# Two-layer adaptive-norm backbone with differential attention, Fourier and gMLP mixing

A Trainium2 kernel in Tile, and a series of changes to it. Each change is traced through the code, then its result is given.

The kernel runs two layers over 1152 tokens held as nine 128-token tiles, with the modulated activations kept transposed in three `H` tiles of 384 tokens, each split into a high and a low float32r part. Per layer, PE interleaves the unit projections with attention, then the gMLP and Fourier branches run, and `out_proj` multiplies the mixed features by `w_out`, adds the residual, normalizes, and in layer 0 writes the next layer's `H` tiles through `make_h`. PSUM is shared by two tags: `S` with two slots of three banks and `mm` with two slots of one bank. SBUF slots are reused heavily: `H2` holds activations during projection and the `wo2` weights during `out_proj`, and `V`, `K` and `A` pass between attention, Fourier tables and output weights. Semaphores come from the tracked reads and writes of each tile, and a slot passes on only when every access of its old tile is done.

## The inputs

The reference program's inputs, by name, type and shape:

~~~text
x_prompt: float32 [1, 128, 1024]
x_sample: float32 [1, 1024, 1024]
c: float32 [1, 1024]
cache_k: float32 [1, 2, 4, 128, 128]
cache_v: float32 [1, 2, 4, 128, 128]
c_ctx: float32 [1024]
w_ada: float32 [2, 1024, 3072]
b_ada: float32 [2, 3072]
w_in: float32 [2, 1024, 3328]
w_out: float32 [2, 1024, 1024]
lam_q1: float32 [2, 64]
lam_k1: float32 [2, 64]
lam_q2: float32 [2, 64]
lam_k2: float32 [2, 64]
subln_w: float32 [2, 128]
fourier_w: float32 [2, 4, 64, 64]
gmlp_ws: float32 [2, 4, 128, 128]
gmlp_bs: float32 [2, 4, 128]
ln_g: float32 [2, 1024]
ln_b: float32 [2, 1024]
~~~

## The kernel

This version passes the check below. Parts that the changes do not touch are left out, as marked.

~~~python
import math
from contextlib import ExitStack
import numpy as np
import concourse.bass as bass
import concourse.tile as tile
from concourse import mybir
from concourse._compat import with_exitstack
F32 = mybir.dt.float32
F32R = mybir.dt.float32r
AF = mybir.ActivationFunctionType
ALU = mybir.AluOpType
AX = mybir.AxisListType
D = 1024
L = 2
H = 4
SEQ_S = 1024
SEQ_P = 128
NT = 9
TOK = 1152
CH = 384
KT = 8
ALPHA = (2.0 * L) ** 0.25
LN_EPS = 1e-5
RMS_EPS = 1e-5
LAM_INIT = [0.8 - 0.6 * math.exp(-0.3 * l) for l in range(L)]
SWAP = [k ^ 16 for k in range(32)]
PACE = 2
SHARE = [1, 1, 1, 1]
EARLY, LATE = 200, 0
MODS_POOL = (1, 5)
MHEAD = 2
MFILL = 500
TAIL = 4
START_X = (1, 2, 0, 1, 1, 1, 1, 2)
START_W = (0, 0, 1, 2, 0, 0, 0, 0)
H_POOL = ()
AFF = 3
NACT = ()
NEARLY = 6
FILL = [1500, 1500, 1700, 3000]
U_Q, U_K, U_V, U_G, U_F, U_GF, U_U, U_VM, U_GM = 0, 4, 8, 12, 16, 18, 20, 22, 24
X_TAGS = {"wr": ("wraw", "woraw", "wada", "tabr", "mr", "ba"), "z": ("zz", "sh", "gt", "vT", "gmt", "gmg", "fot", "vs", "bd", "pqp", "ws", "kc", "vc", "Pp", "modacc"), "Q": ("Q", "bdr", "wsr", "h32"),
          "sq": ("sq", "wft", "dftp", "msq", "bds", "cb")}
X_BUFS = {"wr": 2, "z": 3, "Q": 2, "sq": 3, "X": 2}
X_TAGS = {n: t for t, names in X_TAGS.items() for n in names}
def f(ap):
    return ap.bitcast(F32)
@with_exitstack
def backbone_step(ctx, tc, xs, xp, cT, w_ada, b_ada, w_in, w_out, ckT, cv, lamv, wf, wsT, bsT,
                  ln_g, ln_b, cst, rope, dft, y_s, y_p, new_k, new_v):
    nc = tc.nc
    pe, dve, act, pool, sp = nc.tensor, nc.vector, nc.scalar, nc.gpsimd, nc.sync
    cp = ctx.enter_context(tc.tile_pool(name="cp", bufs=1))
    hp = ctx.enter_context(tc.tile_pool(name="hp", bufs=1))
    wp = ctx.enter_context(tc.tile_pool(name="wp", bufs=3))
    bp = ctx.enter_context(tc.tile_pool(name="bp", bufs=1))
    st = ctx.enter_context(tc.tile_pool(name="st", bufs=4))
    ps = ctx.enter_context(tc.tile_pool(name="ps", bufs=1, space=bass.MemoryType.PSUM))
    dr = ctx.enter_context(tc.tile_pool(name="dr", bufs=1, space=bass.MemoryType.DRAM))
    def psS(shape=(128, 3, 512), name="S"):
        return ps.tile(list(shape), F32, name=name, tag="S", bufs=2)
    def psM(shape=(128, 512), name="mm"):
        return ps.tile(list(shape), F32, name=name, tag="mm", bufs=2)
    def tW(shape, name="w", dt=F32R):
        return wp.tile(list(shape), dt, name=name, tag="W", bufs=3)
    def tX(shape, name="x", dt=F32):
        tag = X_TAGS.get(name, "X")
        return wp.tile(list(shape), dt, name=name, tag=tag, bufs=X_BUFS[tag])
    def tB(tag, shape, name, dt=F32R):
        return bp.tile(list(shape), dt, name=name, tag=tag, bufs=2)
    def tR(shape=(128, TOK), name="r", dt=F32):
        return bp.tile(list(shape), dt, name=name, tag="R", bufs=3)
    def tP(shape=(128, TOK), name="p", dt=F32):
        return bp.tile(list(shape), dt, name=name, tag="P", bufs=3)
    def tA(shape=(128, 2, NT, 256), name="a", dt=F32R):
        return bp.tile(list(shape), dt, name=name, tag="A", bufs=1)
    def small(shape, name, bufs=3, dt=F32):
        return st.tile(list(shape), dt, name=name, tag=name, bufs=bufs)
    cs = cp.tile([128, 256], F32, name="cs")
    sp.dma_start(cs, cst[:, 0:256])
    ident, onesm = cs[:, 0:128], cs[:, 128:256]
    rp = cp.tile([128, 2, SEQ_S], F32, name="rp")
    epsr = cp.tile([128, 1], F32, name="epsr")
    halfn = cp.tile([128, 1], F32, name="halfn")
    dve.memset(epsr, RMS_EPS)
    dve.memset(halfn, -0.5)
    sel2 = cp.tile([128, 2, 2], F32, name="sel2")
# ... lines 88 to 90 left out
    csil = cp.tile([128, KT, 2], F32, name="csil")
    cb = tX([128, 34], "cb")
    modT = [cp.tile([128, 2, KT, 2], F32, name=f"modT{l}") for l in range(L)]
    gate_d = dr.tile([L, 2, D], F32, name="gate_d")
    x1_d = [dr.tile([128, D], F32, name=f"x1_{t}") for t in range(NT)]
    mix_d = [dr.tile([128, NT, 6, 128], F32, name=f"mix_{l}") for l in range(L)]
    neglam = cp.tile([128, L], F32, name="neglam")
    subs = cp.tile([128, L], F32, name="subs")
    def silu_c():
        sp.dma_start(cb, cT)
        c_in = cb[:, 0:16]
        e = tX([128, KT * 2], "gt")
        t = act.activation(e, c_in, AF.Tanh, scale=0.5)
        with tc.issue_after(t.ins):
            act.preload_act_table_set("natural_log_exp_and_others")
        dve.tensor_scalar(e, e, 0.5, 0.5, op0=ALU.mult, op1=ALU.add)
        c2 = csil.rearrange("p k c -> p (k c)")
        dve.tensor_tensor(c2, c_in, e, op=ALU.mult)
    def small_consts():
        lt = tB("K", [128, 512], "lamt", F32)
        sp.dma_start(lt, lamv.partition_broadcast(128))
        pr = tB("V", [128, 256], "lamp", F32)
        dve.tensor_tensor(pr, lt[:, 0:256], lt[:, 256:512], op=ALU.mult)
        s = tX([128, 4], "gt")
        dve.tensor_reduce(s, pr.rearrange("p (a d) -> p a d", a=4), axis=AX.X, op=ALU.add)
        act.activation(s, s, AF.Exp)
        for l in range(L):
            dve.scalar_tensor_tensor(neglam[:, l:l + 1], s[:, L + l:L + l + 1], -LAM_INIT[l], s[:, l:l + 1],
                                     op0=ALU.add, op1=ALU.subtract)
            dve.tensor_scalar(subs[:, l:l + 1], cb[:, 32 + l:33 + l], -0.5 * (1.0 - LAM_INIT[l]), None, op0=ALU.mult)
    def mods_bias(l, part):
        ba = tX([2, D], "ba")
        sp.dma_start(ba, b_ada[l, part * D:(part + 1) * D].partition_broadcast(2))
        return ba
    def mods_finish(l, part, acc, ba):
        for n in range(2):
            dve.tensor_tensor(ba[:, n * 512:(n + 1) * 512], acc[n], ba[:, n * 512:(n + 1) * 512], op=ALU.add)
        if part == 2:
            sp.dma_start(gate_d[l], ba)
            return
        pt = psM((128, KT, 2), "modt")
        for kt in range(KT):
            pe.transpose(pt[:, kt, :], ba[:, kt * 128:(kt + 1) * 128], ident[0:2, 0:2])
        if part == 1:
            dve.tensor_scalar(modT[l][:, 1], pt, 1.0, None, op0=ALU.add)
        else:
            dve.tensor_copy(modT[l][:, 0], pt)
    def mods(l, part):
        acc = [tX([128, D], "macc") for _ in range(2)]
        for kt in range(KT):
            w = tX([128, D], "wada")
            sp.dma_start(w, w_ada[l, kt * 128:(kt + 1) * 128, part * D:(part + 1) * D])
            for c in range(2):
                k = csil[:, kt, c:c + 1]
                if kt == 0:
                    dve.tensor_scalar(acc[c], w, k, None, op0=ALU.mult)
                elif c == 1 and kt in MODS_POOL:
                    act.activation(w, w, AF.Copy, scale=k)
                    pool.tensor_tensor(acc[c], acc[c], w, op=ALU.add)
                else:
                    dve.scalar_tensor_tensor(acc[c], w, k, acc[c], op0=ALU.mult, op1=ALU.add)
            yield 1000
        ba = mods_bias(l, part)
        mres = psS((2, 2, 512), "mres")
        for n in range(2):
            for c in range(2):
                pe.matmul(mres[:, n], lhsT=sel2[:, c], rhs=acc[c][:, n * 512:(n + 1) * 512], start=c == 0, stop=c == 1)
        mods_finish(l, part, [mres[:, n] for n in range(2)], ba)
        yield 1000
    def norm_stats(src, parts=2):
        bs = small([128, 4, 6], "bns", 2)[:, :parts]
        for i in range(parts):
            dve.bn_stats(bs[:, i], src[:, i * D // parts:(i + 1) * D // parts])
        mv = small([128, 2], "mv")
        dve.bn_aggr(mv, bs)
        rs = small([128, 2], "rs")
        dve.tensor_scalar(rs[:, 0:1], mv[:, 1:2], LN_EPS, None, op0=ALU.add)
        pool.tensor_tensor(rs[:, 1:2], rs[:, 0:1], halfn, op=ALU.pow)
        return mv[:, 0:1], rs[:, 1:2]
    def normalize(dst, src, on_act=False):
        mu, rstd = norm_stats(src)
        if on_act:
            nb = small([128, 1], "nb")
            dve.scalar_tensor_tensor(nb, mu, -1.0, rstd, op0=ALU.mult, op1=ALU.mult)
            act.activation(dst, src, AF.Identity, bias=nb, scale=rstd)
        else:
            dve.tensor_scalar(dst, src, mu, rstd, op0=ALU.subtract, op1=ALU.mult)
    def load_x0(t):
        if t in (5, 6, 8):
            xn = tX((128, D), "x0") if t == 5 else tB("K" if t == 6 else "V", (128, D), "x0", F32)
        else:
            xn = (tR if t % 2 else tP)((128, D), "x0")
        sp.dma_start(xn, xp if t == 8 else xs[t * 128:(t + 1) * 128])
        return xn
    Hc = {}
    def new_h(c):
        Hc[c] = hp.tile([128, 2, KT, CH], F32R, name=f"H{c}", tag=f"H{c}", bufs=1)
    def make_h(l, t, xn):
        cnd = 1 if t == 8 else 0
        c, o = t // 3, (t % 3) * 128
        for half in range(2):
            ks = slice(half * 4, half * 4 + 4)
            h32 = tX([128, 4, 128], "h32")
            pt = psS((128, 4, 128), "xt")
            for j in range(4):
                kt = half * 4 + j
                pe.transpose(pt[:, j, :], xn[:, kt * 128:(kt + 1) * 128], ident)
            for j in range(4):
                kt = half * 4 + j
                sc, sh = modT[l][:, 1, kt, cnd:cnd + 1], modT[l][:, 0, kt, cnd:cnd + 1]
                if half == 0 or l:
                    act.activation(h32[:, j], pt[:, j], AF.Identity, bias=sh, scale=sc)
                else:
                    dve.tensor_scalar(h32[:, j], pt[:, j], sc, sh, op0=ALU.mult, op1=ALU.add)
            hi, lo = Hc[c][:, 0, ks, o:o + 128], Hc[c][:, 1, ks, o:o + 128]
            act.activation(hi, h32, AF.Copy)
            pool.tensor_tensor(lo, h32, f(hi), op=ALU.subtract)
    def make_h_pair(l, c, kp, xs3):
        h32 = tX([128, 2, CH], "h32")
        if c == 1 and kp % 2 == 0:
            pts = [psM((128, CH), "xt") for _ in range(2)]
        else:
            pt = psS((128, 2, 512), "xt")
            pts = [pt[:, 0, :CH], pt[:, 1, :CH]]
        for j in range(2):
            kt = 2 * kp + j
            pt = pts[j]
            for i, xn in enumerate(xs3):
                pe.transpose(pt[:, i * 128:(i + 1) * 128], xn[:, kt * 128:(kt + 1) * 128], ident)
            for cnd, sl in ((0, slice(0, 256 if c == 2 else CH)), (1, slice(256, CH))):
                if cnd == 0 or c == 2:
                    sc, sh = modT[l][:, 1, kt, cnd:cnd + 1], modT[l][:, 0, kt, cnd:cnd + 1]
                    if j and c >= AFF:
                        dve.tensor_scalar(h32[:, j, sl], pt[:, sl], sc, sh, op0=ALU.mult, op1=ALU.add)
                    else:
                        act.activation(h32[:, j, sl], pt[:, sl], AF.Identity, bias=sh, scale=sc)
        ks = slice(2 * kp, 2 * kp + 2)
        hi, lo = Hc[c][:, 0, ks], Hc[c][:, 1, ks]
        act.activation(hi, h32, AF.Copy)
        (pool if c * 4 + kp in H_POOL else dve).tensor_tensor(lo, h32, f(hi), op=ALU.subtract)
    def start(proj):
        raw = [hp.tile([128, 3, KT, 256], F32, name="wa", tag=f"H{c}", bufs=1) for c in (1, 2)]
        raw.append(tA((128, 2, KT, 256), "wa", F32))
        raw = [r[:, i] for r in raw for i in range(r.shape[1])]
        xn = []
        new_h(0)
        z = psS(name="z")
        def project(q):
            for kt in (2 * q, 2 * q + 1):
                for i in range(3):
                    for n, (a, b) in enumerate(((0, 0), (0, 1), (1, 0))):
                        pe.matmul(z[:, i, :CH], lhsT=proj.w[i][:, a, kt, :], rhs=Hc[0][:, b, kt, :],
                                  start=kt == 0 and n == 0, stop=kt == KT - 1 and n == 2)
        for q in range(4):
            cols = slice(q * 256, q * 256 + 256)
            for part in (1, 0):
                b = 2 * q + 1 - part
                w = raw[b]
                sp.dma_start(w, w_ada[0, :, part * D + q * 256:part * D + q * 256 + 256].rearrange("(k p) n -> p k n", p=128))
                if b == 3:
# ... lines 251 to 255 left out
                for _ in range(START_W[b]):
                    proj.load_to(proj.loaded, "wraw2" if proj.loaded else "wraw")
                acc = psM((2, 256), "macc")
                for kt in range(KT):
                    pe.matmul(acc, lhsT=csil[:, kt, :], rhs=w[:, kt], start=kt == 0, stop=kt == KT - 1)
                sb = tX([2, 256], "modacc")
                act.activation(sb, acc, AF.Copy)
                pt = psM((128, 2, 2), "modt")
                for j in range(2):
                    pe.transpose(pt[:, j], sb[:, j * 128:(j + 1) * 128], ident[0:2, 0:2])
                bias = cb[:, 16 + part * KT + 2 * q:18 + part * KT + 2 * q].unsqueeze(2).to_broadcast([128, 2, 2])
                dve.scalar_tensor_tensor(modT[0][:, part, 2 * q:2 * q + 2], pt, float(part), bias,
                                         op0=ALU.add, op1=ALU.add)
            make_h_pair(0, 0, q, xn[:3])
            if q:
# ... lines 271 to 283 left out
        for g in late:
            if g:
                g()
        for _ in proj.gen(range(0, 3), together=True, chunks=(1,)):
            pass
        for i in range(max(NEARLY, 6), 9):
            normalize(xn[i], xn[i], on_act=i + 1 in NACT)
        for kp in range(4):
            make_h_pair(0, 2, kp, xn[6:9])
    def load_unit(l, u, hi, lo, eng=pool, name="wraw"):
        raw = tX([128, KT, 128], name)
        sp.dma_start(raw, w_in[l, u].rearrange("p (k m) -> p k m", k=KT))
        act.activation(hi, raw, AF.Copy)
        eng.tensor_tensor(lo, raw, f(hi), op=ALU.subtract)
    def load_w128(l, u, name="wraw"):
        w = tW([128, 2, KT, 128], "w128")
        load_unit(l, u, w[:, 0], w[:, 1], name=name)
        return w
    def load_w256(l, u):
        whi, wlo = tW([128, KT, 256], "whi"), tW([128, KT, 256], "wlo")
        for j in range(2):
            load_unit(l, u + j, whi[:, :, j * 128:(j + 1) * 128], wlo[:, :, j * 128:(j + 1) * 128], dve if j else pool)
        return whi, wlo
    def mm_dims(w, c, late=None):
        z = psM((128, CH), "z")
        n = 0
        for kt in range(KT):
            for a, b in ((0, 0), (0, 1), (1, 0)):
                pe.matmul(z, lhsT=w[:, a, kt, :], rhs=Hc[c][:, b, kt, :], start=n == 0, stop=n == 23)
                n += 1
            if kt == 3 and late:
                late()
            yield 486
        return z
    def mm_tok(w, ts):
# ... lines 319 to 334 left out
    def silu_to(dst, z, tmp):
        act.activation(tmp, z, AF.Exp, scale=-1.0)
        act.activation(tmp, tmp, AF.Ln, bias=1.0)
        act.activation(tmp, tmp, AF.Exp, scale=-1.0)
        dve.tensor_tensor(dst, z, tmp, op=ALU.mult)
    def rotate(z, c, scale, dst, prompt):
# ... lines 341 to 352 left out
        return dst
    def split_k(K, sl, src):
        for m, a, b in ((0, 0, 64), (1, 64, 0)):
            act.activation(K[a:a + 64, m, sl], src[a:a + 64], AF.Copy)
            pool.tensor_tensor(K[b:b + 64, m, sl], src[a:a + 64], f(K[a:a + 64, m, sl]), op=ALU.subtract)
    res = {}
    class KUnit:
        def __init__(self, l, h):
            self.u = (l, U_K + h)
            self.l, self.h = l, h
        def begin(self):
            K = self.K = tB("K", [128, 2, TOK], "K")
            kp = self.kp = small([128, 128], "kp", 2)
            kc = tX([128, 128], "kc")
            sp.dma_start(kc, ckT[self.l, self.h])
            split_k(K, slice(SEQ_S, TOK), kc)
            res["k", self.l, self.h] = K, kp
        def chunk(self, c, z):
            r = rotate(z, c, 1.0, None, self.kp)
            split_k(self.K, slice(c * CH, c * CH + r.shape[1]), r)
            if c == 2:
                sp.dma_start(new_k[self.l, self.h], self.kp)
    class QUnit:
        def __init__(self, l, h):
            self.u = (l, U_Q + h)
            self.key = ("q", l, h)
        def begin(self):
            self.r, self.p = tR(name="qr"), small([128, 128], "qp", 2)
            res[self.key] = self.r, self.p
        def chunk(self, c, z):
            rotate(z, c, 0.125, self.r, self.p)
    class VUnit:
        def __init__(self, l, h):
            self.u = (l, U_V + h)
            self.l, self.h = l, h
        def begin(self):
            V = self.V = tB("V", [128, 2, NT, 128], "V")
            self.vp = small([128, 128], "vp", 2)
            vc = tX([128, 128], "vc")
            sp.dma_start(vc, cv[self.l, self.h])
            act.activation(V[:, 0, 8], vc, AF.Copy)
            pool.tensor_tensor(V[:, 1, 8], vc, f(V[:, 0, 8]), op=ALU.subtract)
            res["v", self.l, self.h] = V, self.vp
        def chunk(self, c, z):
            vT = tX([128, CH], "vT")
            act.activation(vT, z, AF.Copy)
            return lambda: self.turn(c, vT)
        def turn(self, c, vT):
            V = self.V
# ... lines 402 to 412 left out
        def __init__(self, l, u, key):
            self.u = (l, u)
            self.key = key
        def begin(self):
            self.gs = res[self.key] = tR(name="gs")
        def chunk(self, c, z):
            silu_to(self.gs[:, c * CH:(c + 1) * CH], z, tX([128, CH], "gt"))
    finished = set()
    class Units:
        def __init__(self, units):
            self.units, self.w, self.loaded = units, {}, 0
        def load_to(self, i, name="wraw"):
            while self.loaded <= min(i, len(self.units) - 1):
                self.w[self.loaded] = load_w128(*self.units[self.loaded].u, name)
                self.loaded += 1
        def gen(self, which, together=False, chunks=(0, 1, 2)):
            late = None
            for g in ([which] if together else [[i] for i in which]):
                self.load_to(g[-1])
                if chunks[0] == 0:
                    for i in g:
                        self.units[i].begin()
                for c in chunks:
                    for i in g:
                        z = yield from mm_dims(self.w[i], c, late)
                        with tc.high_priority(offset=LATE):
                            late = self.units[i].chunk(c, z)
                        if c == chunks[0] and i == g[0]:
                            self.load_to(g[-1] + 1)
                        yield 0
                for i in g if chunks[-1] == 2 else ():
                    del self.w[i]
                    finished.add(self.units[i].u)
            if late:
                late()
    class Stream:
        def __init__(self, *gens):
            self.gens, self.debt = list(gens), 0.0
        def fill(self, ns):
            self.debt += ns
            while self.gens and self.debt > 0:
                try:
                    self.debt -= next(self.gens[0])
                except StopIteration:
                    self.gens.pop(0)
            if not self.gens:
                self.debt = 0.0
        def until(self, *units):
            while self.gens and not finished.issuperset(units):
                self.debt = 0.0
                self.fill(1)
        def drain(self):
            self.fill(float("inf"))
            self.debt = 0.0
    def softmax_diff(l, p1, p2, zz, name):
        rz = small([128, 2], "rz")
        dve.reciprocal(rz, zz)
        pool.tensor_scalar(p2, p2, rz[:, 1:2], neglam[:, l:l + 1], op0=ALU.mult, op1=ALU.mult)
        return dve.scalar_tensor_tensor(p1, p1, rz[:, 0:1], p2, op0=ALU.mult, op1=ALU.add)
    def square_o(o, n):
        sq = tX([128, 256], "sq")
        act.activation(sq[:, :n], o, AF.Square)
        return sq
    def finish_o(l, o, ms, sq, n, gs, sl):
        pe.matmul(ms, lhsT=onesm, rhs=sq[:, :n], start=True, stop=True)
        dve.scalar_tensor_tensor(gs[:, sl], o, subs[:, l:l + 1], gs[:, sl], op0=ALU.mult, op1=ALU.mult)
        m = tX([128, 256], "msq")[:, :n]
        act.activation(m, ms, AF.Identity, bias=epsr)
        act.activation(sq[:, :n], m, AF.Ln)
        act.activation(sq[:, :n], sq[:, :n], AF.Exp, scale=-0.5)
        pool.tensor_tensor(m, m, sq[:, :n], op=ALU.mult)
        pool.tensor_tensor(m, m, sq[:, :n], op=ALU.mult)
        pool.tensor_tensor(gs[:, sl], gs[:, sl], sq[:, :n], op=ALU.mult)
        dve.scalar_tensor_tensor(gs[:, sl], m, 3.0, gs[:, sl], op0=ALU.subtract, op1=ALU.mult)
    class Head:
        def __init__(self, l, h):
            self.l, self.h = l, h
            (self.K, self.kp), (self.qr, self.qp) = (res.pop((n, l, h)) for n in "kq")
        def begin_values(self):
            (self.V, self.vp), self.gs = (res.pop((n, self.l, self.h)) for n in "vg")
        def pack(self, p):
            qr, qs = self.qr, slice(p * 256, p * 256 + 256)
            Q = self.Q = tX([128, 3, 256], "Q", F32R)
            act.activation(Q[0:64, 0], qr[0:64, qs], AF.Copy)
            act.activation(Q[64:128, 0], qr[0:64, qs], AF.Copy)
            act.activation(Q[64:128, 1], qr[64:128, qs], AF.Copy)
            act.activation(Q[0:64, 1], qr[64:128, qs], AF.Copy)
            pool.tensor_tensor(Q[0:64, 2], qr[0:64, qs], f(Q[0:64, 0]), op=ALU.subtract)
            pool.tensor_tensor(Q[64:128, 2], qr[64:128, qs], f(Q[64:128, 1]), op=ALU.subtract)
            return Q
        def score(self, Q, i, m, zz):
            S, K = psS(), self.K
# ... lines 505 to 514 left out
            P = tP(name="P")
# ... lines 516 to 518 left out
        def transpose(self, i, a):
            if i % 2 == 0:
                self.A = tA()
            T = psS((128, 3, 4, 128), "T")
            ql = slice((i % 2) * 128, (i % 2) * 128 + 128)
            for kt in range(NT):
                pe.transpose(T[:, kt // 3, kt % 3, :], a[:, kt * 128:(kt + 1) * 128], ident)
            hi = self.A[:, 0, :, ql].rearrange("p (c k) q -> p c k q", c=3)
            lo = self.A[:, 1, :, ql].rearrange("p (c k) q -> p c k q", c=3)
            act.activation(hi, T[:, :, 0:3], AF.Copy)
            dve.tensor_tensor(lo, T[:, :, 0:3], f(hi), op=ALU.subtract)
        def values(self, p):
            pv = psS((128, 2, 256), "pv")
            for kt in range(NT):
                for e, (a, b) in enumerate(((0, 0), (0, 1), (1, 0))):
                    pe.matmul(pv[:, 0, :], lhsT=self.V[:, a, kt, :], rhs=self.A[:, b, kt, :],
                              start=kt == 0 and e == 0, stop=kt == 8 and e == 2)
            sq = square_o(pv[:, 0], 256)
            return lambda: finish_o(self.l, pv[:, 0], pv[:, 1], sq, 256, self.gs, slice(p * 256, (p + 1) * 256))
        def store(self):
            sp.dma_start(mix_d[self.l][:, :, self.h, :], self.gs.rearrange("p (t k) -> p t k", t=NT))
        def prompt(self):
# ... lines 541 to 543 left out
            P = tX([128, 2, 128], "Pp")
            for m in range(2):
                S = psM((128, 128), "sp")
# ... lines 547 to 563 left out
    def attention(l, fill):
# ... lines 565 to 568 left out
        for n in range(8 * H + 2):
            h, i = min(n // 8, H - 1), n % 8
            if n < 8 * H:
# ... lines 572 to 575 left out
                if i % 2 == 0:
                    Q = Qn
# ... lines 578 to 622 left out
    TG = [[0, 1], [2, 3], [4, 5], [6, 7], [8]]
# ... lines 624 to 657 left out
    def local_f(l):
        ff = [tX((128, 4, 256), "ff") for _ in range(2)]
        fp = small([128, 1, 256], "fp", 1)
        res["f", l] = ff, fp
        w = load_w256(l, U_F)
        for ts in TG:
            z = yield from mm_tok(w, ts)
            t = ts[0] % 4
            act.activation(fp if ts[0] == 8 else ff[ts[0] // 4][:, t:t + 2], z, AF.Copy)
    def local_gmlp(l):
        ug, vm = (res.pop((n, l)) for n in ("u", "vm"))
        bs = small([128, H], "bs", 1)
        sp.dma_start(bs, bsT[l])
        vr = tA((128, 2, NT, 256), "vr")
        for j in range(2):
            cj = slice(j * 128, (j + 1) * 128)
            ws = tX([128, 2, 128], "ws")
            sp.dma_start(ws, wsT[l, :, 2 * j:2 * j + 2])
            wsr = tX([128, 2, 2, 128], "wsr", F32R)
            split(wsr[:, 0], wsr[:, 1], ws)
            split(vr[:, 0, :, cj], vr[:, 1, :, cj], vm[:, :, cj], dve if j else pool)
            mg = tP((128, NT, 128), "mg")
            for hh in range(2):
                h = 2 * j + hh
                ch = slice(h * 64, (h + 1) * 64)
                for t0, t1 in ((0, 5), (5, 9)):
                    s = psS((128, t1 - t0, 64), "sg")
                    for n, (a, b) in enumerate(((0, 0), (0, 1), (1, 0))):
                        pe.matmul(s, lhsT=wsr[:, a, hh, :], rhs=vr[:, b, t0:t1, ch], start=n == 0, stop=n == 2)
                    dve.scalar_tensor_tensor(mg[:, t0:t1, hh * 64:(hh + 1) * 64], s, bs[:, h:h + 1],
                                             ug[:, t0:t1, ch], op0=ALU.add, op1=ALU.mult)
                    yield 400
            mt = tP((128, NT, 128), "mt")
            pt = psS((128, 3, 4, 128), "mtt")
            for t in range(NT):
                pe.transpose(pt[:, t // 3, t % 3], mg[:, t], ident)
            act.activation(mt.rearrange("p (a t) k -> p a t k", a=3), pt[:, :, 0:3], AF.Copy)
            sp.dma_start(mix_d[l][:, :, 4 + j, :], mt)
            yield 1000
    def split(hi, lo, src, eng=None):
        act.activation(hi, src, AF.Copy)
        (eng or pool).tensor_tensor(lo, src, f(hi), op=ALU.subtract)
    def fourier_weights(l, j):
        wt = tX([128, 64], "wft")
        sp.dma_start(wt, wf[l, j])
        bd = tX([128, 2, 128], "bd")
        pool.memset(bd, 0.0)
        pw = psS((128, 2, 64), "pw")
        bds = tX([128, 2, 128], "bds")
        sp.dma_start(bds, cst[:, 256:512].rearrange("p (q k) -> p q k", q=2))
        for q in range(2):
            pe.matmul(pw[:, q], lhsT=bds[:, q], rhs=wt, start=True, stop=True)
        for g in range(2):
            r = slice(64 * g, 64 * g + 64)
            dve.tensor_copy(bd[r, :, 64 * g:64 * g + 64], pw[r])
        bdr = tX([128, 2, 2, 128], "bdr", F32R)
        split(bdr[:, 0], bdr[:, 1], bd)
        return bdr
    def fourier_tables(l, eo, tab):
        for hf in range(2):
            raw = tX((128, 2, 512), "tabr")
            sp.dma_start(raw, dft[eo, hf].rearrange("p (a n) -> p a n", a=2))
            sl = slice(2 * hf, 2 * hf + 2)
            split(tab[0][:, sl], tab[1][:, sl], raw, dve if hf else pool)
    PASSES = ((0, 0), (0, 1), (1, 0))
    def fourier_prepare(l):
        ff, fp = res.pop(("f", l))
        tab = {1: (tB("K", [128, 4, 512], "tabk"), tB("V", [128, 4, 512], "tabv"))}
        fourier_tables(l, 1, tab[1])
        yield 0
        fo, bdr = [], []
        for j in range(2):
            cj = slice(j * 128, (j + 1) * 128)
            w = tW((128, 4, 4, 128), "fo")
            fo.append(w)
            for eo, op in ((1, ALU.subtract), (0, ALU.add)):
                t = tX((128, 4, 128), "fot")
                dve.tensor_tensor(t, ff[0][:, :, cj], ff[1][:, :, cj], op=op)
                split(w[:, 2 * eo], w[:, 2 * eo + 1], t, pool if eo else dve)
            yield 0
        for j in range(2):
            bdr.append(fourier_weights(l, j))
            yield 0
        ta = tA((128, 2, 4, 512), "taba")
        tab[0] = ta[:, 0], ta[:, 1]
        fourier_tables(l, 0, tab[0])
        res["four", l] = fo, bdr, tab, fp
        yield 0
    def local_fourier(l):
        gsf = [res.pop(("gf", l, j)) for j in range(2)]
        fo, bdr, tab, fp = res.pop(("four", l))
        dftp = tX((128, 256), "dftp")
        sp.dma_start(dftp, cst[:, 512:768])
        for j in range(2):
            cj = slice(j * 128, (j + 1) * 128)
            w, bd = fo[j], bdr[j]
            PQ = tW((128, 2, 2, 2, 256), "PQ")
            F = res["F", l, j] = tR(name="F")
            sp_ = psS((128, 256), "dftp")
            pe.matmul(sp_, lhsT=fp[:, 0, cj], rhs=dftp, start=True, stop=True)
            pq = tX((128, 2, 256), "pqp", F32R)
            act.activation(pq[:, 0], sp_, AF.Copy)
            dve.tensor_tensor(pq[:, 1], sp_, f(pq[:, 0]), op=ALU.subtract)
            yield 500
            e512 = small([128, 2, 2], "e512", 2, F32R)
            for eo in (1, 0):
                s = psM((128, 2, 256), "dft")
                n = 0
                for lt in range(4):
                    for a, b in PASSES:
                        pe.matmul(s, lhsT=w[:, 2 * eo + a, lt, :], rhs=tab[eo][b][:, lt, :],
                                  start=n == 0, stop=n == 11)
                        n += 1
                    yield 650
                act.activation(PQ[:, 0, :, eo, :], s, AF.Copy)
                dve.tensor_tensor(PQ[:, 1, :, eo, :], s, f(PQ[:, 0, :, eo, :]), op=ALU.subtract)
            for b in range(2):
                dve.tensor_copy(e512[:, b], f(PQ[:, b, 1, 0, 0:1]).to_broadcast([128, 2]))
                dve.memset(f(PQ[:, b, 1, 0, 0:1]), 0.0)
            uv = psS((128, 3, 512), "uv")
            n = 0
            for q in range(2):
                for a, b in PASSES:
                    pe.matmul(uv[:, 2, 0:128], lhsT=bd[:, a, q], rhs=pq[:, b, q * 128:(q + 1) * 128],
                              start=n == 0, stop=n == 5)
                    n += 1
            for n, (a, b) in enumerate(PASSES):
                pe.matmul(uv[:, 2, 128:130], lhsT=bd[:, a, 0], rhs=e512[:, b], start=n == 0, stop=n == 2)
            for q in range(2):
                for n, (a, b) in enumerate(PASSES):
                    pe.matmul(uv[:, q], lhsT=bd[:, a, q], rhs=PQ[:, b, q], start=n == 0, stop=n == 2)
            yield 2500
            U = uv[:, 0].rearrange("p (e k) -> p e k", e=2)
            vs = tX((128, 2, 256), "vs")
            act.activation(vs, uv[:, 1].rearrange("p (e k) -> p e k", e=2), AF.Copy)
            act.activation(F[:, 512:513], uv[:, 2, 128:129], AF.Copy)
            act.activation(F[:, SEQ_S:], uv[:, 2, 0:128], AF.Copy)
            dve.tensor_tensor(F[:, 0:512].rearrange("p (k e) -> p e k", e=2), U, vs, op=ALU.add)
            dve.tensor_tensor(F[:, 1022:513:-2], U[:, 0, 1:], vs[:, 0, 1:], op=ALU.subtract)
            dve.tensor_tensor(F[:, 1023:512:-2], U[:, 1], vs[:, 1], op=ALU.subtract)
            dve.tensor_tensor(F, F, gsf[j], op=ALU.mult)
    def load_w_out(l):
        wo = {}
        def load(kt, hi, lo):
            raw = tX((128, D), "woraw")
            sp.dma_start(raw, w_out[l, kt * 128:(kt + 1) * 128, :])
            split(hi, lo, raw, dve if kt in (1, 2, 3) else pool)
            wo[kt] = hi, lo
        for kt, tg in ((0, "V"), (1, "K"), (7, "V")):
            t = tB(tg, [128, 2, D], "wob")
            load(kt, t[:, 0], t[:, 1])
        h2 = hp.tile([128, 6, D], F32R, name="wo2", tag="H2", bufs=1)
        for i, kt in enumerate((2, 3, 6)):
            load(kt, h2[:, 2 * i], h2[:, 2 * i + 1])
        ta = tA((128, 4, D), "woa")
        for i, kt in enumerate((4, 5)):
            load(kt, ta[:, 2 * i], ta[:, 2 * i + 1])
        return wo
    MIX = (0, 1, 2, 3, 6, 7, 4, 5)
    def load_mix(l, t, first=False):
        mr = tX((128, 6, 128), "mr0" if first else "mr")
        sp.dma_start(mr, mix_d[l][:, t])
        mx = hp.tile([128, 2, KT, 128], F32R, name="mx0", tag="H1", bufs=1) if first else tW((128, 2, KT, 128), "mx")
        split(mx[:, 0, 0:6], mx[:, 1, 0:6], mr, dve if t == 8 else pool)
        return mx
    def out_proj(l, wo, mx):
        gate = tR((128, D), "gate")
        ln = tB("K", [128, 2, D], "ln", F32)
        lng, lnb = ln[:, 0], ln[:, 1]
        sp.dma_start(gate, gate_d[l, 0:1, :].partition_broadcast(128))
        sp.dma_start(lng, ln_g[l:l + 1].partition_broadcast(128))
        sp.dma_start(lnb, ln_b[l:l + 1].partition_broadcast(128))
        F = [res.pop(("F", l, j)) for j in range(2)]
        for t in (0, 1, 2, 3, 4, 5, 8, 6, 7):
            if t:
                mx = load_mix(l, t)
            x = tP((128, D), "xr")
            sp.dma_start(x, x1_d[t] if l else (xp if t == 8 else xs[t * 128:(t + 1) * 128]))
            for j in range(2):
                split(mx[:, 0, 6 + j], mx[:, 1, 6 + j], F[j][:, t * 128:(t + 1) * 128], pool if t else dve)
            r = tX((128, D), "rr")
            last = l + 1 == L and t == 7
            nc_ = TAIL if last else 2
            w = D // nc_
            for n in range(nc_):
                z = psM((128, w), "y")
                ns = slice(n * w, (n + 1) * w)
                i = 0
                for k, kt in enumerate(MIX):
                    for a, b in PASSES:
                        pe.matmul(z, lhsT=mx[:, a, k, :], rhs=wo[kt][b][:, ns], start=i == 0, stop=i == 23)
                        i += 1
                dve.tensor_tensor(r[:, ns], z, gate[:, ns], op=ALU.mult)
                dve.scalar_tensor_tensor(r[:, ns], x[:, ns], ALPHA, r[:, ns], op0=ALU.mult, op1=ALU.add)
            if t in (5, 8):
                c = 1 if t == 5 else 0
                sp.dma_start(gate, gate_d[l, c:c + 1, :].partition_broadcast(128))
            if last:
                mu, rstd = norm_stats(r, nc_)
                for ns in (slice(0, 512), slice(512, D)):
                    dve.scalar_tensor_tensor(r[:, ns], r[:, ns], mu, lng[:, ns], op0=ALU.subtract, op1=ALU.mult)
                for ns in (slice(0, 512), slice(512, D)):
                    dve.scalar_tensor_tensor(r[:, ns], r[:, ns], rstd, lnb[:, ns], op0=ALU.mult, op1=ALU.add)
                    sp.dma_start(y_s[t * 128:(t + 1) * 128, ns], r[:, ns])
                continue
            normalize(r, r, on_act=True)
            pool.tensor_tensor(r, r, lng, op=ALU.mult)
            dve.tensor_tensor(r, r, lnb, op=ALU.add)
            if l + 1 < L:
                sp.dma_start(x1_d[t], r)
                normalize(x, r, on_act=True)
                if t // 3 not in Hc:
                    new_h(t // 3)
                make_h(l + 1, t, x)
            else:
                sp.dma_start(y_p if t == 8 else y_s[t * 128:(t + 1) * 128], r)
    def projection(l):
        units = []
        for h in range(H):
            units += [KUnit(l, h), VUnit(l, h), QUnit(l, h), GUnit(l, U_G + h, ("g", l, h))]
        return Units(units)
    silu_c()
    proj = projection(0)
    start(proj)
    for l in range(L):
        if l:
            proj = projection(l)
        fill = Stream(proj.gen(range(0, 3), together=True, chunks=(0, 1, 2) if l else (2,)), proj.gen(range(3, 4 * H)),
                      local_vm(l), local_u(l), local_f(l))
        extra = [mods(l, 2)] + ([mods(l + 1, 0), mods(l + 1, 1)] if l + 1 < L else [])
        extra = Stream(*extra)
        with tc.manual_schedule(engines={mybir.EngineType.PE}):
            for n, (h, step) in enumerate(attention(l, fill)):
                fill.fill(FILL[h] * SHARE[step])
                if h >= MHEAD:
                    extra.fill(MFILL)
        extra.drain()
        fill.drain()
        post = Stream(local_gmlp(l), fourier_prepare(l))
        fill.gens.append(Units([GUnit(l, U_GF + j, ("gf", l, j)) for j in range(2)]).gen(range(2)))
        fill.fill(1000)
        while fill.gens:
            post.fill(700)
            fill.fill(1500)
        post.drain()
        Hc.clear()
        Stream(local_fourier(l)).drain()
        out_proj(l, load_w_out(l), load_mix(l, 0, first=True))
def _constants():
    g = np.arange
    cst = np.zeros((128, 768), np.float32)
    cst[:, 0:128] = np.eye(128)
    cst[:, 128:256] = 1.0 / 128
    a = 2 * np.pi * (np.outer(g(64), g(64)) % 64) / 64
    for i in range(2):
        s = slice(64 * i, 64 * i + 64)
        cst[s, 256 + 64 * i:320 + 64 * i] = np.cos(a)
        cst[s, 384 + 64 * i:448 + 64 * i] = -np.sin(a)
    a = 2 * np.pi * (np.outer(g(128), g(128)) % 128) / 128
    cst[:, 512:640] = np.cos(a) / math.sqrt(128 * 64)
    cst[:, 640:768] = np.sin(a) / math.sqrt(128 * 64)
    inv = (np.float32(10000.0) ** (-g(16, dtype=np.float32) / np.float32(16))).astype(np.float32)
    tok = g(SEQ_S)
    rope = np.zeros((128, 2, SEQ_S), np.float32)
    for p in range(128):
        ax, half, fr = (p % 64) // 32, (p % 32) // 16, p % 16
        pos = (tok // 64 if ax == 0 else tok % 64).astype(np.float32)
        ang = (pos * inv[fr]).astype(np.float32).astype(np.float64)
        rope[p, 0] = np.cos(ang)
        rope[p, 1] = np.sin(ang) * (1 if half else -1)
    l = g(512)[:, None]
    dft = np.zeros((2, 512, 512), np.float64)
    for eo in range(2):
        k = (2 * g(256) + eo)[None, :]
        a = 2 * np.pi * ((l * k) % 1024) / 1024
        dft[eo, :, :256] = np.cos(a) / 256
        dft[eo, :, 256:] = np.sin(a) / 256
    dft[0, :, 256] = np.where(g(512) % 2, -1.0, 1.0) / 256
    dft = dft.astype(np.float32)
    d = dft.reshape(2, 2, 2, 128, 512).transpose(0, 1, 3, 2, 4).reshape(2, 2, 128, 1024)
    return cst, rope, d
def kernel(**inputs):
# ... lines 940 to 963 left out
    }
    outs = {"y_s": (SEQ_S, D), "y_p": (SEQ_P, D), "new_k": (L, H, 128, SEQ_P), "new_v": (L, H, SEQ_P, 128)}
    arrays = {f"in_{k}_dram": np.ascontiguousarray(v) for k, v in arrays.items()}
    nc = bacc.Bacc("TRN2", target_bir_lowering=False, num_devices=1, dynamic_dma_scratch_size=1024)
    args = [nc.dram_tensor(k, v.shape, mybir.dt.from_np(v.dtype), kind="ExternalInput").ap()
            for k, v in arrays.items()]
    args += [nc.dram_tensor(f"out_{k}_dram", s, F32, kind="ExternalOutput").ap() for k, s in outs.items()]
    with tile.TileContext(nc, schedule_with_timeline_sim=True) as tc:
        backbone_step(tc, *args)
    r = run_bass_kernel_spmd(nc, [arrays], core_ids=[0]).results[0]
    o = {k: r[f"out_{k}_dram"] for k in outs}
    return (o["y_p"][None], o["y_s"][None], o["new_k"].transpose(0, 1, 3, 2)[None], o["new_v"][None])
~~~

## The check

Each version is built for the chip and then run in the instruction-level simulator with its race detector on. The run must end, and the outputs must be finite and agree with the reference within bounds. A version can fail by a data race (a PSUM bank conflict among them), a semaphore race, a deadlock, NaN or inf, wrong values, a read of memory that it has not written, or a refusal by the build. The simulator fills memory that was never written with NaN and refuses most reads of bytes that still belong to an earlier tile. Tile gives a tile its slot at its first write; tiles of one tag take their slots in the order in which the code first writes them, while other ready work may be reordered; a deadlock over slots is found when the kernel is built.

## Change 1, to the kernel above

~~~diff
--- before.py
+++ after.py
@@ -852,14 +852,6 @@
             if t in (5, 8):
                 c = 1 if t == 5 else 0
                 sp.dma_start(gate, gate_d[l, c:c + 1, :].partition_broadcast(128))
-            if last:
-                mu, rstd = norm_stats(r, nc_)
-                for ns in (slice(0, 512), slice(512, D)):
-                    dve.scalar_tensor_tensor(r[:, ns], r[:, ns], mu, lng[:, ns], op0=ALU.subtract, op1=ALU.mult)
-                for ns in (slice(0, 512), slice(512, D)):
-                    dve.scalar_tensor_tensor(r[:, ns], r[:, ns], rstd, lnb[:, ns], op0=ALU.mult, op1=ALU.add)
-                    sp.dma_start(y_s[t * 128:(t + 1) * 128, ns], r[:, ns])
-                continue
             normalize(r, r, on_act=True)
             pool.tensor_tensor(r, r, lng, op=ALU.mult)
             dve.tensor_tensor(r, r, lnb, op=ALU.add)
~~~

The change deletes the special branch that finished token tile 7 of the last layer in `out_proj`, so that tile now goes through `normalize`, the `lng`/`lnb` steps and the common store. Two things are to be checked: whether `norm_stats` with its default two parts covers every column of `r` that the `TAIL` pieces write, and whether all rows of `y_s` for tile 7 are still stored.

With the branch gone, tile 7 of the last layer still takes `nc_ = TAIL if last else 2`, so `w` is 256 and four `ns` slices fill `r` from 0 to 1024. `normalize(r, r, on_act=True)` calls `norm_stats(src)` with `parts=2`. `bs` is cut to two entries, and `bn_stats` reads columns 0:512 and 512:1024, two `TAIL` pieces each. The reads of `r` wait for the `dve` writes of those pieces, and `bn_aggr` sees only the two entries just written.

`nb` is `-mu * rstd`, so the `AF.Identity` activation yields `(r - mu) * rstd` over all 1024 columns. The `pool` multiply by `lng` and the `dve` add of `lnb` then give the same expression that the branch computed in halves.

At `l` = 1 the test `l + 1 < L` reads 2 < 2, so the `else` arm runs. For `t` = 7 it stores the full `r` to `y_s[896:1024]`, 128 rows of 1024 columns. No new tile is held across tiles by this path.

Verdict: it passes the check.

Result: the version passed the check.

## Change 2, to the kernel above

~~~diff
--- before.py
+++ after.py
@@ -191,7 +191,7 @@
         for half in range(2):
             ks = slice(half * 4, half * 4 + 4)
             h32 = tX([128, 4, 128], "h32")
-            pt = psS((128, 4, 128), "xt")
+            pt = psM((128, 4, 128), "xt")
             for j in range(4):
                 kt = half * 4 + j
                 pe.transpose(pt[:, j, :], xn[:, kt * 128:(kt + 1) * 128], ident)
~~~

The change makes `make_h` take its transpose target `pt` from the `mm` tag through `psM` instead of from the `S` tag through `psS`. Two things are to be checked: whether the (128, 4, 128) tile fits one `mm` slot and its four transposes leave each other's columns intact, and whether the `mm` slots shared by `xt` and `y` are always released without a circular wait.

`pt` holds 4 × 128 = 512 fp32 per partition, 2 KiB, which is one bank and one `mm` slot. Each transpose writes its own 128 columns. The Trainium skill's PSUM page says a `first_mm` write clears written bits, not data, and nothing here accumulates, so the four blocks survive.

Per tile, `mm` now serves two `y` and two `xt` tiles from two slots, in code order. In layer 0 the order ends 8, 6, 7. Tile 8 calls `new_h(2)`, whose single `H2` slot is held by `wo2`; every tile's matmuls read `wo[2]`, `wo[3]` and `wo[6]` there, through tile 7. So both `h32` tiles of tile 8 fill, then sit in the two `Q` slots, because `act.activation(hi, h32, AF.Copy)` cannot write.

Tile 6 transposes into two `xt` tiles, taking both `mm` slots. Emptying them needs `h32`, so `Q`, so `H2`, so tile 7's matmuls on `wo2`. Tile 7's first `y` needs an `mm` slot, and both are held by tile 6's `xt`. The circle is closed.

Verdict: it deadlocks.

Result: the version deadlocked.

~~~text
DeadlockException: Deadlock detected!
Tile K_7272 (needed by I-7276, InstActivation from kernel.py::356) is waiting for a slot of tag 'K' (without tag= or offset=, a tile's tag is its name) of pool 'bp' (bufs=2); all of that tag's slots are held by ln_6216, wob_6178.
Tile V_7280 (needed by I-7284, InstActivation from kernel.py::393) is waiting for a slot of tag 'V' (without tag= or offset=, a tile's tag is its name) of pool 'bp' (bufs=2); all of that tag's slots are held by wob_6173, wob_6183.
Tile H2_7000 (needed by I-7011, InstActivation from kernel.py::206) is waiting for a slot of tag 'H2' (without tag= or offset=, a tile's tag is its name) of pool 'hp' (bufs=1); all of that tag's slots are held by wo2_6188.
[cut]
~~~

## Change 3, on top of change 1

This one passes the check and is taken as given; later changes start from it.

~~~diff
--- before.py
+++ after.py
@@ -30,7 +30,6 @@
 MODS_POOL = (1, 5)
 MHEAD = 2
 MFILL = 500
-TAIL = 4
 START_X = (1, 2, 0, 1, 1, 1, 1, 2)
 START_W = (0, 0, 1, 2, 0, 0, 0, 0)
 H_POOL = ()
@@ -834,14 +833,11 @@
             x = tP((128, D), "xr")
             sp.dma_start(x, x1_d[t] if l else (xp if t == 8 else xs[t * 128:(t + 1) * 128]))
             for j in range(2):
-                split(mx[:, 0, 6 + j], mx[:, 1, 6 + j], F[j][:, t * 128:(t + 1) * 128], pool if t else dve)
+                split(mx[:, 0, 6 + j], mx[:, 1, 6 + j], F[j][:, t * 128:(t + 1) * 128])
             r = tX((128, D), "rr")
-            last = l + 1 == L and t == 7
-            nc_ = TAIL if last else 2
-            w = D // nc_
-            for n in range(nc_):
-                z = psM((128, w), "y")
-                ns = slice(n * w, (n + 1) * w)
+            for n in range(2):
+                z = psM((128, 512), "y")
+                ns = slice(n * 512, (n + 1) * 512)
                 i = 0
                 for k, kt in enumerate(MIX):
                     for a, b in PASSES:
~~~

## Change 4, on top of change 3

~~~diff
--- before.py
+++ after.py
@@ -30,6 +30,8 @@
 MODS_POOL = (1, 5)
 MHEAD = 2
 MFILL = 500
+MIX_AT = 5
+W_AT = (0, 1, 2, 3, 4, 15)
 START_X = (1, 2, 0, 1, 1, 1, 1, 2)
 START_W = (0, 0, 1, 2, 0, 0, 0, 0)
 H_POOL = ()
@@ -156,10 +158,10 @@
                 pe.matmul(mres[:, n], lhsT=sel2[:, c], rhs=acc[c][:, n * 512:(n + 1) * 512], start=c == 0, stop=c == 1)
         mods_finish(l, part, [mres[:, n] for n in range(2)], ba)
         yield 1000
-    def norm_stats(src, parts=2):
-        bs = small([128, 4, 6], "bns", 2)[:, :parts]
-        for i in range(parts):
-            dve.bn_stats(bs[:, i], src[:, i * D // parts:(i + 1) * D // parts])
+    def norm_stats(src):
+        bs = small([128, 2, 6], "bns")
+        for i in range(2):
+            dve.bn_stats(bs[:, i], src[:, i * 512:(i + 1) * 512])
         mv = small([128, 2], "mv")
         dve.bn_aggr(mv, bs)
         rs = small([128, 2], "rs")
@@ -796,22 +798,22 @@
             dve.tensor_tensor(F[:, 1023:512:-2], U[:, 1], vs[:, 1], op=ALU.subtract)
             dve.tensor_tensor(F, F, gsf[j], op=ALU.mult)
     def load_w_out(l):
-        wo = {}
         def load(kt, hi, lo):
             raw = tX((128, D), "woraw")
             sp.dma_start(raw, w_out[l, kt * 128:(kt + 1) * 128, :])
-            split(hi, lo, raw, dve if kt in (1, 2, 3) else pool)
-            wo[kt] = hi, lo
-        for kt, tg in ((0, "V"), (1, "K"), (7, "V")):
+            split(hi, lo, raw, dve if kt % 2 else pool)
+            return {kt: (hi, lo)}
+        for kt, tg in ((0, "V"), (1, "K")):
             t = tB(tg, [128, 2, D], "wob")
-            load(kt, t[:, 0], t[:, 1])
+            yield load(kt, t[:, 0], t[:, 1])
         h2 = hp.tile([128, 6, D], F32R, name="wo2", tag="H2", bufs=1)
         for i, kt in enumerate((2, 3, 6)):
-            load(kt, h2[:, 2 * i], h2[:, 2 * i + 1])
+            yield load(kt, h2[:, 2 * i], h2[:, 2 * i + 1])
+        t = tB("V", [128, 2, D], "wob")
+        yield load(7, t[:, 0], t[:, 1])
         ta = tA((128, 4, D), "woa")
         for i, kt in enumerate((4, 5)):
-            load(kt, ta[:, 2 * i], ta[:, 2 * i + 1])
-        return wo
+            yield load(kt, ta[:, 2 * i], ta[:, 2 * i + 1])
     MIX = (0, 1, 2, 3, 6, 7, 4, 5)
     def load_mix(l, t, first=False):
         mr = tX((128, 6, 128), "mr0" if first else "mr")
@@ -854,7 +856,7 @@
             if l + 1 < L:
                 sp.dma_start(x1_d[t], r)
                 normalize(x, r, on_act=True)
-                if t // 3 not in Hc:
+                if t % 3 == 0:
                     new_h(t // 3)
                 make_h(l + 1, t, x)
             else:
@@ -881,6 +883,7 @@
                     extra.fill(MFILL)
         extra.drain()
         fill.drain()
+        wo, w_out_parts = {}, load_w_out(l)
         post = Stream(local_gmlp(l), fourier_prepare(l))
         fill.gens.append(Units([GUnit(l, U_GF + j, ("gf", l, j)) for j in range(2)]).gen(range(2)))
         fill.fill(1000)
@@ -888,9 +891,15 @@
             post.fill(700)
             fill.fill(1500)
         post.drain()
-        Hc.clear()
-        Stream(local_fourier(l)).drain()
-        out_proj(l, load_w_out(l), load_mix(l, 0, first=True))
+        four = local_fourier(l)
+        for n, _ in enumerate(four):
+            if n == MIX_AT:
+                mx = load_mix(l, 0, first=True)
+            if n in W_AT:
+                wo.update(next(w_out_parts))
+        for w in w_out_parts:
+            wo.update(w)
+        out_proj(l, wo, mx)
 def _constants():
     g = np.arange
     cst = np.zeros((128, 768), np.float32)
~~~

The change makes `load_w_out` a generator stepped inside `local_fourier` at `W_AT`, loads the first `mx` at `MIX_AT`, and replaces the `Hc` membership test with `t % 3 == 0`, besides simplifying `norm_stats`. Two things are to be checked: whether the third `V` allocation can get its slot once `tabv` is last read, and whether `Hc[t // 3]` is a live tile at every `make_h` call.

`local_fourier` yields ten times per `j`: `n` = 0 to 9, then 10 to 19. `W_AT` requests `kt` 0, 1, 2, 3, 6 at `n` = 0 to 4 and `kt` 7 at 15. `tabv` is last read by the `eo` = 1 matmuls of `j` = 1, written before the yield `n` = 14. `V` has two slots, for `tabv` and the first `wob`, so the third allocation gets its slot once those earlier matmuls are done. This place holds.

The tile order is `(0, 1, 2, 3, 4, 5, 8, 6, 7)`, and 8 % 3 is 2. Tile 8 therefore calls `make_h` without `new_h(2)`, and with `Hc.clear()` gone it writes layer 0's `Hc[2]`. That tile keeps the only `H2` slot until those writes. `wo2` needs the slot, tile 8's `y` matmuls need `wo2`, and its `make_h` needs that `y`. The circle closes, and tile 0 already stalls on `wo2`.

A second fault follows: `new_h(2)` at tile 6 would leave columns 256:384 unwritten for layer 1. The deadlock comes first, at build.

Verdict: it deadlocks.

Result: the version deadlocked.

~~~text
DeadlockException: Deadlock detected!
Tile xr_6566 (needed by I-6567, InstDMACopy from kernel.py::836) is waiting for a slot of tag 'P' of pool 'bp' (bufs=3); all of that tag's slots are held by xr_6220, xr_6336, xr_6451.
Tile woraw_6081 (needed by I-6082, InstDMACopy from kernel.py::803) is waiting for a slot of tag 'wr' of pool 'wp' (bufs=2); all of that tag's slots are held by woraw_6067, woraw_6074.
Tile wo2_6066 (needed by I-6069, InstActivation from kernel.py::699) is waiting for a slot of tag 'H2' of pool 'hp' (bufs=1); all of that tag's slots are held by H2_479.
Tile K_7272 (needed by I-7276, InstActivation from kernel.py::357) is waiting for a slot of tag 'K' (without tag= or offset=, a tile's tag is its name) of pool 'bp' (bufs=2); all of that tag's slots are held by ln_6216, wob_6058.
[cut]
~~~

## Change 5, on top of change 3

~~~diff
--- before.py
+++ after.py
@@ -30,6 +30,7 @@
 MODS_POOL = (1, 5)
 MHEAD = 2
 MFILL = 500
+W_AT = 0
 START_X = (1, 2, 0, 1, 1, 1, 1, 2)
 START_W = (0, 0, 1, 2, 0, 0, 0, 0)
 H_POOL = ()
@@ -156,10 +157,10 @@
                 pe.matmul(mres[:, n], lhsT=sel2[:, c], rhs=acc[c][:, n * 512:(n + 1) * 512], start=c == 0, stop=c == 1)
         mods_finish(l, part, [mres[:, n] for n in range(2)], ba)
         yield 1000
-    def norm_stats(src, parts=2):
-        bs = small([128, 4, 6], "bns", 2)[:, :parts]
-        for i in range(parts):
-            dve.bn_stats(bs[:, i], src[:, i * D // parts:(i + 1) * D // parts])
+    def norm_stats(src):
+        bs = small([128, 2, 6], "bns")
+        for i in range(2):
+            dve.bn_stats(bs[:, i], src[:, i * 512:(i + 1) * 512])
         mv = small([128, 2], "mv")
         dve.bn_aggr(mv, bs)
         rs = small([128, 2], "rs")
@@ -796,22 +797,22 @@
             dve.tensor_tensor(F[:, 1023:512:-2], U[:, 1], vs[:, 1], op=ALU.subtract)
             dve.tensor_tensor(F, F, gsf[j], op=ALU.mult)
     def load_w_out(l):
-        wo = {}
         def load(kt, hi, lo):
             raw = tX((128, D), "woraw")
             sp.dma_start(raw, w_out[l, kt * 128:(kt + 1) * 128, :])
-            split(hi, lo, raw, dve if kt in (1, 2, 3) else pool)
-            wo[kt] = hi, lo
-        for kt, tg in ((0, "V"), (1, "K"), (7, "V")):
+            split(hi, lo, raw, dve if kt % 2 else pool)
+            return {kt: (hi, lo)}
+        for kt, tg in ((0, "V"), (1, "K")):
             t = tB(tg, [128, 2, D], "wob")
-            load(kt, t[:, 0], t[:, 1])
+            yield load(kt, t[:, 0], t[:, 1])
         h2 = hp.tile([128, 6, D], F32R, name="wo2", tag="H2", bufs=1)
         for i, kt in enumerate((2, 3, 6)):
-            load(kt, h2[:, 2 * i], h2[:, 2 * i + 1])
+            yield load(kt, h2[:, 2 * i], h2[:, 2 * i + 1])
+        t = tB("V", [128, 2, D], "wob")
+        yield load(7, t[:, 0], t[:, 1])
         ta = tA((128, 4, D), "woa")
         for i, kt in enumerate((4, 5)):
-            load(kt, ta[:, 2 * i], ta[:, 2 * i + 1])
-        return wo
+            yield load(kt, ta[:, 2 * i], ta[:, 2 * i + 1])
     MIX = (0, 1, 2, 3, 6, 7, 4, 5)
     def load_mix(l, t, first=False):
         mr = tX((128, 6, 128), "mr0" if first else "mr")
@@ -854,7 +855,7 @@
             if l + 1 < L:
                 sp.dma_start(x1_d[t], r)
                 normalize(x, r, on_act=True)
-                if t // 3 not in Hc:
+                if t % 3 == 0:
                     new_h(t // 3)
                 make_h(l + 1, t, x)
             else:
@@ -881,6 +882,7 @@
                     extra.fill(MFILL)
         extra.drain()
         fill.drain()
+        wo, w_out_parts = {}, load_w_out(l)
         post = Stream(local_gmlp(l), fourier_prepare(l))
         fill.gens.append(Units([GUnit(l, U_GF + j, ("gf", l, j)) for j in range(2)]).gen(range(2)))
         fill.fill(1000)
@@ -888,9 +890,15 @@
             post.fill(700)
             fill.fill(1500)
         post.drain()
-        Hc.clear()
-        Stream(local_fourier(l)).drain()
-        out_proj(l, load_w_out(l), load_mix(l, 0, first=True))
+        four = local_fourier(l)
+        for n, _ in enumerate(four):
+            if n == W_AT:
+                mx = load_mix(l, 0, first=True)
+            if n >= W_AT:
+                wo.update(next(w_out_parts, {}))
+        for w in w_out_parts:
+            wo.update(w)
+        out_proj(l, wo, mx)
 def _constants():
     g = np.arange
     cst = np.zeros((128, 768), np.float32)
~~~

The change makes `load_w_out` a generator stepped at every yield of `local_fourier` from `W_AT` on, and calls `new_h` when `t % 3 == 0` instead of testing a cleared `Hc`. Two things are to be checked: whether each `make_h` call writes a current `Hc` tile in the printed tile order, and whether the `V` and `A` weight tiles can get slots while `tabv` and `taba` have reads left.

`out_proj` walks `(0, 1, 2, 3, 4, 5, 8, 6, 7)` and calls `new_h` for 0, 3 and 6 only. Tile 8 comes before 6, and `Hc` is no longer cleared, so `make_h(l + 1, t, x)` for tile 8 writes columns 256:384 of layer 0's `Hc[2]`. Tag `H2` has `bufs=1`, so that old tile keeps the slot until tile 8 is done. `wo2`, requested at `n` = 2, waits for the slot. Tile 8's `x` comes from its `y`, whose matmuls read `wo[2]`, `wo[3]` and `wo[6]` inside `wo2`. Each waits on the next: `wo2`, old `Hc[2]`, tile 8's `make_h`, tile 8's `y`, `wo2`. Meanwhile the raw tiles of `kt` 2 and 3 fill both `wr` slots and `xr` of tiles 0, 1, 2 fill all three `P` slots.

The second `V` weight is requested at `n` = 5 and `woa` at `n` = 6, while `tabv` is read through `n` = 14 and `taba` through 18. The remaining Fourier steps allocate nothing in `V`, `A` or `wr`, so those waits would end.

Tile 6's fresh `Hc[2]` would also lack tile 8's columns, but the build stops before any read.

Verdict: it deadlocks.

Result: the version deadlocked.

~~~text
DeadlockException: Deadlock detected!
Tile xr_6566 (needed by I-6567, InstDMACopy from kernel.py::835) is waiting for a slot of tag 'P' of pool 'bp' (bufs=3); all of that tag's slots are held by xr_6220, xr_6336, xr_6451.
Tile woraw_6086 (needed by I-6087, InstDMACopy from kernel.py::802) is waiting for a slot of tag 'wr' of pool 'wp' (bufs=2); all of that tag's slots are held by woraw_6072, woraw_6079.
Tile wo2_6071 (needed by I-6074, InstActivation from kernel.py::698) is waiting for a slot of tag 'H2' of pool 'hp' (bufs=1); all of that tag's slots are held by H2_479.
Tile K_7272 (needed by I-7276, InstActivation from kernel.py::356) is waiting for a slot of tag 'K' (without tag= or offset=, a tile's tag is its name) of pool 'bp' (bufs=2); all of that tag's slots are held by ln_6216, wob_6063.
[cut]
~~~

## Change 6, on top of change 3

~~~diff
--- before.py
+++ after.py
@@ -156,10 +156,10 @@
                 pe.matmul(mres[:, n], lhsT=sel2[:, c], rhs=acc[c][:, n * 512:(n + 1) * 512], start=c == 0, stop=c == 1)
         mods_finish(l, part, [mres[:, n] for n in range(2)], ba)
         yield 1000
-    def norm_stats(src, parts=2):
-        bs = small([128, 4, 6], "bns", 2)[:, :parts]
-        for i in range(parts):
-            dve.bn_stats(bs[:, i], src[:, i * D // parts:(i + 1) * D // parts])
+    def norm_stats(src):
+        bs = small([128, 2, 6], "bns")
+        for i in range(2):
+            dve.bn_stats(bs[:, i], src[:, i * 512:(i + 1) * 512])
         mv = small([128, 2], "mv")
         dve.bn_aggr(mv, bs)
         rs = small([128, 2], "rs")
@@ -800,7 +800,7 @@
         def load(kt, hi, lo):
             raw = tX((128, D), "woraw")
             sp.dma_start(raw, w_out[l, kt * 128:(kt + 1) * 128, :])
-            split(hi, lo, raw, dve if kt in (1, 2, 3) else pool)
+            split(hi, lo, raw, dve if kt % 2 else pool)
             wo[kt] = hi, lo
         for kt, tg in ((0, "V"), (1, "K"), (7, "V")):
             t = tB(tg, [128, 2, D], "wob")
@@ -881,6 +881,7 @@
                     extra.fill(MFILL)
         extra.drain()
         fill.drain()
+        wo, w_out_parts = {}, load_w_out(l)
         post = Stream(local_gmlp(l), fourier_prepare(l))
         fill.gens.append(Units([GUnit(l, U_GF + j, ("gf", l, j)) for j in range(2)]).gen(range(2)))
         fill.fill(1000)
~~~

The change calls `load_w_out(l)` once more before the `post` stream, assigns `kt` parity to the split engines, and fixes `norm_stats` at two parts. Two things are to be checked: whether `Hc[2]` keeps its `H2` slot until the last `GUnit` projection has read it, and whether the `V`, `K` and `A` slots can pass through both loads and the Fourier tiles without a circular wait.

`load_w_out` is a plain function, so the new line emits all eight loads at once, before the two `GUnit` projections are appended to `fill`. Their `mm_dims` at `c` = 2 reads `Hc[2]`, which therefore keeps the single `H2` slot. `wo2` waits for it.

Tag `wr` has two slots, used in code order. The `woraw` tiles of `kt` 0, 1 and 7 empty into `V`, `K`, `V` and leave. Those of `kt` 2 and 3 take both slots, and their `act.activation(hi, src, AF.Copy)` must write `wo2`. The `GUnit` weights enter through `wraw`, also `wr`, written later, behind the `woraw` of 6, 4 and 5. So `wo2` waits on `Hc[2]`, `Hc[2]` on the projections, the projections on `wraw`, and `wraw` on `woraw` tiles that wait on `wo2`.

`V` and `K` would pass on, since nothing reads this `wo` after its own splits. `A` is caught as a consequence: `woa` precedes `vr` in its one slot, and its raw tile is stuck behind `kt` 6, which stalls `local_gmlp` too.

Verdict: it deadlocks.

Result: the version deadlocked.

~~~text
DeadlockException: Deadlock detected!
Tile bs_12425 (needed by I-12426, InstDMACopy from kernel.py::669) is waiting for a slot of tag 'bs' (without tag= or offset=, a tile's tag is its name) of pool 'st' (bufs=1); all of that tag's slots are held by bs_5750.
Tile woraw_5721 (needed by I-5722, InstDMACopy from kernel.py::802) is waiting for a slot of tag 'wr' of pool 'wp' (bufs=2); all of that tag's slots are held by woraw_5713, woraw_5717.
Tile wo2_5712 (needed by I-5715, InstActivation from kernel.py::697) is waiting for a slot of tag 'H2' of pool 'hp' (bufs=1); all of that tag's slots are held by H2_479.
Tile bds_5962 (needed by I-5963, InstDMACopy from kernel.py::706) is waiting for a slot of tag 'sq' of pool 'wp' (bufs=3); all of that tag's slots are held by bds_5948, wft_5943, wft_5957.
[cut]
~~~

## Change 7, on top of change 3

~~~diff
--- before.py
+++ after.py
@@ -156,10 +156,10 @@
                 pe.matmul(mres[:, n], lhsT=sel2[:, c], rhs=acc[c][:, n * 512:(n + 1) * 512], start=c == 0, stop=c == 1)
         mods_finish(l, part, [mres[:, n] for n in range(2)], ba)
         yield 1000
-    def norm_stats(src, parts=2):
-        bs = small([128, 4, 6], "bns", 2)[:, :parts]
-        for i in range(parts):
-            dve.bn_stats(bs[:, i], src[:, i * D // parts:(i + 1) * D // parts])
+    def norm_stats(src):
+        bs = small([128, 2, 6], "bns")
+        for i in range(2):
+            dve.bn_stats(bs[:, i], src[:, i * 512:(i + 1) * 512])
         mv = small([128, 2], "mv")
         dve.bn_aggr(mv, bs)
         rs = small([128, 2], "rs")
@@ -800,7 +800,7 @@
         def load(kt, hi, lo):
             raw = tX((128, D), "woraw")
             sp.dma_start(raw, w_out[l, kt * 128:(kt + 1) * 128, :])
-            split(hi, lo, raw, dve if kt in (1, 2, 3) else pool)
+            split(hi, lo, raw, dve if kt % 2 else pool)
             wo[kt] = hi, lo
         for kt, tg in ((0, "V"), (1, "K"), (7, "V")):
             t = tB(tg, [128, 2, D], "wob")
@@ -835,8 +835,9 @@
             for j in range(2):
                 split(mx[:, 0, 6 + j], mx[:, 1, 6 + j], F[j][:, t * 128:(t + 1) * 128])
             r = tX((128, D), "rr")
+            y = psS((128, 2, 512), "y")
             for n in range(2):
-                z = psM((128, 512), "y")
+                z = y[:, n]
                 ns = slice(n * 512, (n + 1) * 512)
                 i = 0
                 for k, kt in enumerate(MIX):
~~~

The change puts both output halves of `out_proj` into one `psS` tile `y` instead of two `psM` tiles, fixes `norm_stats` at two parts, and splits `load_w_out` residuals by `kt` parity. Two things are to be checked: whether each `y[:, n]` accumulates in a bank of its own, and whether the two `S` slots pass between `y` and the `xt` tiles of `make_h` without a circular wait.

`y` is (128, 2, 512) fp32, so `y[:, 0]` and `y[:, 1]` are 2048 bytes each and lie in two banks of one three-bank `S` slot. Each half starts its own group at `i == 0`, and the Trainium skill's PSUM page limits what that start clears to its own bank. The halves do not disturb each other. `norm_stats` fills both entries it aggregates, and the parity split touches SBUF only.

In layer 0 the `S` order ends `y` and two `xt` for tile 8, then the same for tile 6 and for tile 7, over two slots. Tile 8's `new_h(2)` waits for `H2`, held by `wo2`, which all tiles through 7 read. Its two `h32` tiles stay in both `Q` slots, because `hi` has no place to go.

Tile 6's two `xt` tiles then take both `S` slots. Their readers must write `h32`, which waits for `Q`, which waits for `H2`, which waits for tile 7's matmuls on `wo2`. Those matmuls write `y`, which waits for an `S` slot held by tile 6's `xt`. No step in this circle can move.

Verdict: it deadlocks.

Result: the version deadlocked.

~~~text
DeadlockException: Deadlock detected!
Tile K_7263 (needed by I-7267, InstActivation from kernel.py::355) is waiting for a slot of tag 'K' (without tag= or offset=, a tile's tag is its name) of pool 'bp' (bufs=2); all of that tag's slots are held by ln_6216, wob_6178.
Tile V_7271 (needed by I-7275, InstActivation from kernel.py::392) is waiting for a slot of tag 'V' (without tag= or offset=, a tile's tag is its name) of pool 'bp' (bufs=2); all of that tag's slots are held by wob_6173, wob_6183.
Tile sh_7305 (needed by I-7307, InstStreamShuffle from kernel.py::347) is waiting for a slot of tag 'z' of pool 'wp' (bufs=3); all of that tag's slots are held by kc_7265, vc_7273, zz_7304.
[cut]
~~~
